# A change to a kernel

A Trainium2 kernel in Tile. Each change is traced through the code before it is run; then its result is given, and at the end why.

## The inputs

From the reference program:

~~~python
D_MODEL = 1024
BATCH = 1
SEQ = 512
DEPTH = 2
MEM_LEN = 256
MIX_WIDTH = D_MODEL
A_WIDTH = MIX_WIDTH // 2
HGRN_HEAD_DIM = 128
HGRN_HEADS = A_WIDTH // HGRN_HEAD_DIM
HGRN_CHUNK = 64
B_WIDTH = MIX_WIDTH - A_WIDTH
CONV_WIDTH = 31
C_WIDTH = MIX_WIDTH // 2
MOBA_HEAD_DIM = 64
MOBA_HEADS = C_WIDTH // MOBA_HEAD_DIM
MOBA_BLOCK = 256
MOBA_TOPK = 3
MOBA_QCHUNK = 64
D_WIDTH = MIX_WIDTH - C_WIDTH
SGU_CHUNK = 128
SGU_GROUPS = 4
SGU_GROUP_DIM = D_WIDTH // SGU_GROUPS
XA_HEADS = 4
XA_HEAD_DIM = D_MODEL // XA_HEADS
FFN_HIDDEN = ((-(-8 * D_MODEL // 3) + 255) // 256) * 256
EVEN_IN = 4 * A_WIDTH + 2 * B_WIDTH
ODD_IN = 3 * C_WIDTH + 2 * D_WIDTH
N_EVEN = (DEPTH + 1) // 2
N_ODD = DEPTH // 2
EPS = 1e-6
kernel_name = 'hybrid_hgrn2_conv_moba_sgu_trunk'
_first_inputs = setup_inputs
_narrow_inputs = setup_inputs
~~~

The reference program's inputs, by name, type and shape:

~~~text
x: float32 [1, 512, 1024]
mem: float32 [1, 256, 1024]
norm_mix: float32 [2, 1024]
norm_xattn: float32 [2, 1024]
norm_ffn: float32 [2, 1024]
mem_norm: float32 [1024]
final_norm: float32 [1024]
w_in_ab: float32 [1, 1024, 3072]
w_out_ab: float32 [1, 1024, 1024]
hgrn_lower_bounds: float32 [3, 512]
hgrn_out_norm: float32 [1, 512]
conv_dw_w: float32 [1, 31, 512]
conv_dw_b: float32 [1, 512]
conv_ln_g: float32 [1, 512]
conv_ln_b: float32 [1, 512]
w_in_cd: float32 [1, 1024, 2560]
w_out_cd: float32 [1, 1024, 1024]
sgu_ln_g: float32 [1, 512]
sgu_ln_b: float32 [1, 512]
sgu_w: float32 [1, 4, 128, 128]
sgu_b: float32 [1, 4, 128]
xa_wq: float32 [2, 1024, 1024]
xa_wkv: float32 [2, 1024, 2048]
xa_wo: float32 [2, 1024, 1024]
ffn_w_in: float32 [2, 1024, 5632]
ffn_w_out: float32 [2, 2816, 1024]
~~~

## The kernel

This version passes the check below. Parts that the changes do not touch are left out, as marked.

~~~python
from contextlib import ExitStack
import concourse.bass as bass
import concourse.tile as tile
from concourse import mybir
from concourse.masks import make_identity
from concourse._compat import with_exitstack
F32 = mybir.dt.float32
F32R = mybir.dt.float32r
I32 = mybir.dt.int32
AF = mybir.ActivationFunctionType
ALU = mybir.AluOpType
AX = mybir.AxisListType
P = 128
D = 1024
KT = D // P
T = 512
NT = T // P
MEM = 256
FH = 2816
HT = FH // P
EPS = 1e-6
NEG = -3.0e38
SLOTS = 68
class Trunk:
    def __init__(self, ctx, tc, a, out):
        self.tc, self.nc, self.a, self.out = tc, tc.nc, a, out
        self.n = 0
        pool = lambda name, bufs, **k: ctx.enter_context(tc.tile_pool(name=name, bufs=bufs, **k))
        self.const = pool("const", 1)
        self.resid = pool("resid", 1)
        self.big = pool("big", SLOTS)
        self.wraw = pool("wraw", 5)
        self.wsplit = pool("wsplit", 3)
        self.small = pool("small", 6)
        self.acc = pool("acc", 4, space=bass.MemoryType.PSUM)
        self.aux = pool("aux", 4, space=bass.MemoryType.PSUM)
    def uid(self, s):
        self.n += 1
        return f"{s}_{self.n}"
    def t(self, s, dt=F32):
        return self.big.tile([P, T], dt, tag="b", name=self.uid(s))
    def pair(self, s):
        return self.t(s + "h", F32R), self.t(s + "l", F32R)
    def pacc(self, s="acc"):
        return self.acc.tile([P, 512], F32, tag="acc", name=self.uid(s))
    def paux(self, s="aux"):
        return self.aux.tile([P, 512], F32, tag="aux", name=self.uid(s))
    def sm(self, s, n, dt=F32):
        return self.small.tile([P, n], dt, tag=f"s{n}", name=self.uid(s))
    def mm3(self, out, lhs, rhs, start, stop):
        seq = ((lhs[0], rhs[0]), (lhs[0], rhs[1]), (lhs[1], rhs[0]))
        for i, (w, x) in enumerate(seq):
            self.nc.tensor.matmul(out, lhsT=w, rhs=x, start=start and i == 0, stop=stop and i == 2,
                                  skip_group_check=True)
    def mm(self, out, lhs, rhs, start=True, stop=True):
        self.nc.tensor.matmul(out, lhsT=lhs, rhs=rhs, start=start, stop=stop, skip_group_check=True)
    def split(self, src, hi, lo):
        self.nc.scalar.activation(hi, src, AF.Copy)
        self.nc.vector.tensor_sub(lo, src, hi.bitcast(F32))
    def unit(self, w, k0, nk, c0, nc_):
        nc = self.nc
        raw = self.wraw.tile([P, nk, nc_], F32, tag="wr", name=self.uid("wr"))
        nc.sync.dma_start(raw, w[k0 * P:(k0 + nk) * P, c0:c0 + nc_].rearrange("(k p) c -> p k c", p=P))
        hi = self.wsplit.tile([P, nk, nc_], F32R, tag="wh", name=self.uid("wh"))
        lo = self.wsplit.tile([P, nk, nc_], F32R, tag="wl", name=self.uid("wl"))
        self.split(raw, hi, lo)
        return hi, lo
    def proj_t(self, w, c0, acts, n=T, k0=0, order=None):
        accs = [self.pacc("pt") for _ in range(2)]
        ks = order or list(range(len(acts)))
        groups = [ks[i:i + 4] for i in range(0, len(ks), 4)]
        for gi, g in enumerate(groups):
            hi, lo = self.unit(w, k0 + g[0], len(g), c0, 256)
            for m in range(2):
                for i, k in enumerate(g):
                    s = slice(m * P, (m + 1) * P)
                    self.mm3(accs[m][:, :n], (hi[:, i, s], lo[:, i, s]), acts[k],
                             start=gi == 0 and i == 0,
                             stop=gi == len(groups) - 1 and i == len(g) - 1)
        return accs
    def proj_tok(self, w, c0, acts, nt=NT):
        accs = [self.pacc("pk") for _ in range(nt)]
        for u in range(len(acts) // 2):
            hi, lo = self.unit(w, 2 * u, 2, c0, 512)
            for t in range(nt):
                s = slice(t * P, (t + 1) * P)
                for i in range(2):
                    xh, xl = acts[2 * u + i]
                    self.mm3(accs[t], (xh[:, s], xl[:, s]), (hi[:, i], lo[:, i]),
                             start=u == 0 and i == 0, stop=u == len(acts) // 2 - 1 and i == 1)
        return accs
    def constants(self):
        nc, a, c = self.nc, self.a, self.const
        self.ident = c.tile([P, P], F32, name="ident")
        make_identity(nc, self.ident)
        rows = c.tile([P, P], F32, name="vec_rows")
        nc.vector.memset(rows, 0.0)
        self.col = {}
        at = 0
        for name, v in (("mix0", a["norm_mix"][0]), ("mix1", a["norm_mix"][1]),
                        ("xa0", a["norm_xattn"][0]), ("xa1", a["norm_xattn"][1]),
                        ("ffn0", a["norm_ffn"][0]), ("ffn1", a["norm_ffn"][1]),
                        ("mem", a["mem_norm"]), ("final", a["final_norm"]),
                        ("onorm", a["hgrn_out_norm"][0]), ("cb", a["conv_dw_b"][0]),
                        ("cg", a["conv_ln_g"][0]), ("cbeta", a["conv_ln_b"][0])):
            n = v.shape[0] // P
            nc.scalar.dma_start(rows[at:at + n], v.rearrange("(k p) -> k p", p=P))
            self.col[name] = at
            at += n
        vecs = c.tile([P, P], F32, name="vecs")
        ps = self.paux("vec")
        nc.tensor.transpose(ps[:, :P], rows, self.ident)
        nc.vector.tensor_copy(vecs, ps[:, :P])
        self.vecs = vecs
        crow = c.tile([P, P], F32, name="conv_rows")
        nc.vector.memset(crow, 0.0)
        nc.scalar.dma_start(crow[:124], a["conv_dw_w"][0].rearrange("k (i p) -> (k i) p", p=P))
        self.cw = c.tile([P, P], F32, name="cw")
        ps = self.paux("cvec")
        nc.tensor.transpose(ps[:, :P], crow, self.ident)
        nc.vector.tensor_copy(self.cw, ps[:, :P])
        def ones(name, v, n):
            o = c.tile([P, n], F32, name=name)
            nc.vector.memset(o, v)
            return o
        self.o1024 = ones("o1024", 1.0 / 1024, 1)
        self.o512 = ones("o512", 1.0 / 512, P)
        self.o128 = ones("o128", 1.0 / 128, 1)
        self.mhalf = ones("mhalf", -0.5, 4)
    def vcol(self, name, k):
        i = self.col[name] + k
        return self.vecs[:, i:i + 1]
    def hgrn_constants(self):
        nc, c, a = self.nc, self.const, self.a
        self.tri = c.tile([P, 4, P], F32, name="tri")
# ... lines 136 to 139 left out
        self.rev = c.tile([P, P], F32, name="rev")
# ... lines 141 to 160 left out
    def tok_rstd(self, ms, n, s):
# ... lines 162 to 164 left out
        return r
    def spread(self, r, n=NT):
        ps = self.paux("spread")
        for t in range(n):
# ... lines 169 to 171 left out
        ps = self.paux("cst")
# ... lines 173 to 177 left out
        hi, lo = self.pair("xg")
        gc = self.vcol(g, k)
        nc.scalar.activation(hi, src, AF.Copy, scale=gc)
        nc.vector.scalar_tensor_tensor(lo, src, gc, hi.bitcast(F32), op0=ALU.mult, op1=ALU.subtract)
# ... lines 182 to 192 left out
    def new_x(self):
        self.xg = [None] * KT
        self.ssum = None
    def x_norm(self):
        ps = self.colsum_tok(self.ssum, self.o1024)
# ... lines 198 to 202 left out
    def load_x(self):
# ... lines 204 to 206 left out
        for t in range(NT):
            xt = self.wraw.tile([P, D], F32, tag="wr", name=self.uid("xin"))
# ... lines 209 to 212 left out
        for k in range(KT):
# ... lines 214 to 216 left out
            xk = self.resid.tile([P, T], F32, name=f"x{k}", tag=f"x{k}")
            nc.vector.tensor_copy(xk, ps)
            self.x.append(xk)
            self.x_part(k, xk, "mix0")
    def out_proj(self, w, acts, g, order=None, k0=0, partial=False):
        nc = self.nc
        if not partial:
            self.new_x()
        for mp in range(KT // 2):
            accs = self.proj_t(w, mp * 256, acts, order=order, k0=k0)
            for i in range(2):
                k = 2 * mp + i
                nc.vector.tensor_add(self.x[k], self.x[k], accs[i])
                if not partial:
                    if g is not None:
                        self.x_part(k, self.x[k], g)
                    else:
                        self.square(k, self.x[k])
                        self.final_part(k)
    def mem_kv(self, l):
        nc = self.nc
        mem, w = self.a["mem"][0], self.a["xa_wkv"][l]
        nm = MEM // P
        min_, ms = [], self.sm("mss", 4)
        for t in range(nm):
            mt = self.wraw.tile([P, D], F32, tag="wr", name=self.uid("min"))
            nc.sync.dma_start(mt, mem[t * P:(t + 1) * P])
            for h in range(2):
                junk = self.t("junk")
                nc.scalar.activation(junk, mt[:, h * 512:(h + 1) * 512], AF.Square,
                                     accum_out=ms[:, 2 * t + h:2 * t + h + 1])
            min_.append(mt)
        mt2 = self.sm("mt2", 2)
        for t in range(nm):
            nc.vector.tensor_add(mt2[:, t:t + 1], ms[:, 2 * t:2 * t + 1], ms[:, 2 * t + 1:2 * t + 2])
        nc.vector.tensor_scalar(mt2, mt2, 1.0 / D, None, op0=ALU.mult)
        rm = self.tok_rstd(mt2, nm, "mr")
        rmb = self.t("rmb")
        nc.vector.tensor_copy(rmb[:, :MEM], self.spread(rm, nm)[:, :MEM])
        acts = []
        for kp in range(KT // 2):
            ps = self.paux("mt")
            for i in range(2):
                for t in range(nm):
                    k = 2 * kp + i
                    nc.tensor.transpose(ps[:, i * MEM + t * P:i * MEM + (t + 1) * P],
                                        min_[t][:, k * P:(k + 1) * P], self.ident)
            hi, lo = self.pair("mg")
            for i in range(2):
                s = slice(i * MEM, (i + 1) * MEM)
                gc = self.vcol("mem", 2 * kp + i)
                nc.scalar.activation(hi[:, s], ps[:, s], AF.Copy, scale=gc)
                nc.vector.scalar_tensor_tensor(lo[:, s], ps[:, s], gc, hi[:, s].bitcast(F32),
                                               op0=ALU.mult, op1=ALU.subtract)
                acts.append((hi[:, s], lo[:, s]))
        kT = []
        for hp in range(KT // 2):
            accs = self.proj_t(w, hp * 256, acts, n=MEM)
            hi, lo = self.pair("kT")
            f = self.t("kf")
            for i in range(2):
                s = slice(i * MEM, (i + 1) * MEM)
                nc.vector.tensor_mul(f[:, s], accs[i][:, :MEM], rmb[:, :MEM])
                self.split(f[:, s], hi[:, s], lo[:, s])
                kT.append((hi[:, s], lo[:, s]))
        v = [[None] * 2 for _ in range(nm)]
        for half in range(2):
            accs = self.proj_tok(w, D + half * 512, acts, nt=nm)
            for t in range(nm):
                hi, lo = self.pair("vx")
                nc.scalar.activation(hi, accs[t], AF.Copy, scale=rm[:, t:t + 1])
                nc.vector.scalar_tensor_tensor(lo, accs[t], rm[:, t:t + 1], hi.bitcast(F32),
                                               op0=ALU.mult, op1=ALU.subtract)
                v[t][half] = (hi, lo)
        self.kv = kT, v
    def cross(self, l):
        nc = self.nc
        wq, wo = self.a["xa_wq"][l], self.a["xa_wo"][l]
        kT, v = self.kv
        nm = MEM // P
        o = [None] * KT
        for h in range(4):
            accs = self.proj_t(wq, h * 256, self.xg)
            q = []
            for i in range(2):
                hi, lo = self.pair("q")
                self.split(accs[i], hi, lo)
                q.append((hi, lo))
            if h == 0:
                self.x_norm()
                rs, nrs = self.sm("rs", 4), self.sm("nrs", 4)
                nc.vector.tensor_scalar(rs, self.r, 1.0 / 16, None, op0=ALU.mult)
                nc.vector.tensor_scalar(nrs, self.r, -1.0 / 16, None, op0=ALU.mult)
            pt = [self.paux("pt") for _ in range(nm)]
            for tp in range(NT // 2):
                ps = self.paux("sc")
                for i in range(2):
                    ts = slice((2 * tp + i) * P, (2 * tp + i + 1) * P)
                    for k in range(2):
                        self.mm3(ps[:, i * MEM:(i + 1) * MEM], (q[k][0][:, ts], q[k][1][:, ts]), kT[2 * h + k],
                                 start=k == 0, stop=k == 1)
                mx, nb, su, ri = (self.sm(s, 2) for s in ("mx", "nb", "su", "ri"))
                nc.vector.reduce_max(mx, ps.rearrange("p (a b) -> p a b", a=2), axis=AX.X)
                nc.vector.tensor_mul(nb, mx, nrs[:, 2 * tp:2 * tp + 2])
                p = self.t("p")
                for i in range(2):
                    s = slice(i * MEM, (i + 1) * MEM)
                    nc.scalar.activation(p[:, s], ps[:, s], AF.Exp, bias=nb[:, i:i + 1],
                                         scale=rs[:, 2 * tp + i:2 * tp + i + 1], accum_out=su[:, i:i + 1])
                nc.vector.reciprocal(ri, su)
                for i in range(2):
                    s = slice(i * MEM, (i + 1) * MEM)
                    nc.gpsimd.tensor_scalar(p[:, s], p[:, s], ri[:, i:i + 1], 1.0, op0=ALU.mult, op1=ALU.mult)
                    for m in range(nm):
                        t = 2 * tp + i
                        nc.tensor.transpose(pt[m][:, t * P:(t + 1) * P],
                                            p[:, i * MEM + m * P:i * MEM + (m + 1) * P], self.ident)
            pT = []
            for m in range(nm):
                hi, lo = self.pair("pT")
                self.split(pt[m], hi, lo)
                pT.append((hi, lo))
            for e in range(2):
                ac = self.pacc("xo")
                c = h * 256 + e * P
                half, cs = c // 512, slice(c % 512, c % 512 + P)
                for m in range(nm):
                    self.mm3(ac, (v[m][half][0][:, cs], v[m][half][1][:, cs]), pT[m], start=m == 0, stop=m == nm - 1)
                hi, lo = self.pair("o")
                self.split(ac, hi, lo)
                o[2 * h + e] = (hi, lo)
        self.out_proj(wo, o, f"ffn{l}")
    def ffn(self, l):
        nc = self.nc
        wi, wo = self.a["ffn_w_in"][l], self.a["ffn_w_out"][l]
        xg = self.xg
        j0 = 0
        for part, nj in enumerate((12, 10)):
# ... lines 355 to 373 left out
            last = part == 1
            g = ("mix1" if l == 0 else None) if last else None
            self.out_proj(wo, h, g, k0=j0, partial=not last)
            j0 += nj
    def conv(self, i, c):
        nc = self.nc
        o = self.t("cv")
        wk = lambda k: self.cw[:, 4 * k + i:4 * k + i + 1]
        nc.vector.tensor_scalar(o, c, wk(30), self.vcol("cb", i), op0=ALU.mult, op1=ALU.add)
        for s in range(1, 31):
            nc.vector.scalar_tensor_tensor(o[:, s:], c[:, :T - s], wk(30 - s), o[:, s:],
                                           op0=ALU.mult, op1=ALU.add)
        return o
    def conv_norm(self, cv):
        nc = self.nc
        cs = self.t("cs")
        nc.gpsimd.tensor_add(cs, cv[0], cv[1])
        for i in (2, 3):
            nc.gpsimd.tensor_add(cs, cs, cv[i])
        mu = self.paux("mu")
        self.mm(mu, self.o512, cs)
        for i in range(4):
            nc.vector.tensor_sub(cv[i], cv[i], mu)
            sq = cs if i == 0 else self.t("csq")
            nc.scalar.activation(sq, cv[i], AF.Square)
            if i:
                nc.gpsimd.tensor_add(cs, cs, sq)
        ps = self.colsum_tok(cs, self.o512[:, :1])
        r = self.tok_rstd(ps[:, :NT], NT, "cn")
        rb = self.spread(r)
        out = []
        for i in range(4):
            nc.vector.tensor_mul(cv[i], cv[i], rb)
            nc.scalar.activation(cv[i], cv[i], AF.Silu, scale=self.vcol("cg", i), bias=self.vcol("cbeta", i))
            hi, lo = self.pair("ob")
            self.split(cv[i], hi, lo)
            out.append((hi, lo))
        return out
    def hgrn_head(self, h, q, sg, lnf, kf, kd, v):
        nc = self.nc
        hs = slice(h * P, (h + 1) * P)
        ps = self.paux("cum")
        for t in range(NT):
            self.mm(ps[:, t * P:(t + 1) * P], lnf[t][:, hs], self.tri[:, 0])
        ep, en = self.t("ep"), self.t("en")
        nc.scalar.activation(ep, ps, AF.Exp)
        nc.scalar.activation(en, ps, AF.Exp, scale=-1.0)
        ps = self.paux("kfT")
        for t in range(NT):
            nc.tensor.transpose(ps[:, t * P:(t + 1) * P], kf[t][:, hs], self.ident)
        nc.vector.tensor_mul(en, ps, en)
        nc.vector.tensor_mul(q, q, ep)
        ps = self.paux("att")
        for t in range(NT):
            s = slice(t * P, (t + 1) * P)
            self.mm(ps[:, s], en[:, s], q[:, s])
        am = self.t("am")
        nc.gpsimd.memset(am, 0.0)
        nc.vector.copy_predicated(am, self.tri.rearrange("p a b -> p (a b)").bitcast(I32), ps)
        st = [self.t("st") for _ in range(2)]
        prev = None
        for n in range(7):
            if n % 4 == 0:
                ps = self.paux("kv")
            half = slice(64 * (n % 2), 64 * (n % 2) + 64)
            kvs = ps[:, (n % 4) * P:(n % 4 + 1) * P]
            self.mm(kvs, kd[n // 2][half, hs], v[n // 2][half, hs])
            new = st[n // 4][:, (n % 4) * P:(n % 4 + 1) * P]
            if prev is None:
                nc.vector.tensor_copy(new, kvs)
            else:
                nc.vector.scalar_tensor_tensor(new, prev, ep[:, n * 64 + 63:n * 64 + 64], kvs,
                                               op0=ALU.mult, op1=ALU.add)
            prev = new
        po = self.paux("po")
        for t in range(NT):
            s = slice(t * P, (t + 1) * P)
            self.mm(po[:, s], v[t][:, hs], am[:, s], start=t == 0, stop=False)
        for n in range(1, 8):
            m = n - 1
            self.mm(po[:, n * 64:(n + 1) * 64], st[m // 4][:, (m % 4) * P:(m % 4 + 1) * P],
                    q[:, n * 64:(n + 1) * 64], start=False, stop=n == 7)
        sq = self.t("hsq")
        nc.scalar.activation(sq, po, AF.Square)
        o = self.t("ho")
        nc.vector.scalar_tensor_tensor(o, po, self.vcol("onorm", h), sg, op0=ALU.mult, op1=ALU.mult)
        r = self.tok_rstd(self.colsum_tok(sq, self.o128)[:, :NT], NT, "hn")
        nc.vector.tensor_mul(o, o, self.spread(r))
        hi, lo = self.pair("oa")
        self.split(o, hi, lo)
        return hi, lo
    def mixer0(self):
        nc = self.nc
        w = self.a["w_in_ab"][0]
        xg = self.xg
        cv = []
        for cp in range(2):
            bb = self.proj_t(w, 2560 + cp * 256, xg)
            if cp == 0:
                self.x_norm()
                self.x_norm_bc()
# ... lines 475 to 480 left out
            for i in range(2):
                c = self.t("c")
                nc.vector.tensor_mul(c, aa[i], self.rb)
                nc.vector.tensor_mul(c, c, s[i])
                cv.append(c)
        ff = self.proj_tok(w, 512, xg)
        lnf, kf, kd, v = [], [], [], []
        for t in range(NT):
            f, ln = self.t("f"), self.t("lnf")
            nc.scalar.activation(f, ff[t], AF.Sigmoid, scale=self.r[:, t:t + 1])
            nc.vector.tensor_mul(f, f, self.oml)
# ... lines 492 to 501 left out
        for t in range(NT):
            ps = self.paux("rev")
            self.mm(ps, self.rev, lnf[t])
            k = self.t("kd")
            nc.scalar.activation(k, ps, AF.Exp)
            nc.vector.tensor_mul(k, k, kf[t])
            kd.append(k)
        o = [None] * KT
        cvo = []
        for hp in range(2):
            gg = self.proj_t(w, 1536 + hp * 256, xg)
            sg = []
            for i in range(2):
                g = self.t("sg")
# ... lines 516 to 519 left out
            for i in range(2):
                q = self.t("hq")
                nc.vector.tensor_mul(q, qq[i], self.rb)
                nc.scalar.activation(q, q, AF.Silu)
                h = 2 * hp + i
                o[h] = self.hgrn_head(h, q, sg[i], lnf, kf, kd, v)
                cvo.append(self.conv(h, cv[h]))
        self.mem_kv(0)
        o[4:] = self.conv_norm(cvo)
        self.out_proj(self.a["w_out_ab"][0], o, "xa0", order=[4, 5, 6, 7, 0, 1, 2, 3])
    def moba_head(self, h, q, k, vz, rs, nrs, ac):
        nc = self.nc
        hs = slice((h % 2) * 64, (h % 2) * 64 + 64)
        qh, ql = q[h // 2]
        kh, kl = k[h // 2]
        p = []
        for t in range(NT):
            n = (t + 1) * P
            w = max(n, 256)
            ts = slice(t * P, n)
            ps = self.paux("ms")
            self.mm3(ps[:, :w], (qh[hs, ts], ql[hs, ts]), (kh[hs, :w], kl[hs, :w]), True, True)
            nc.vector.tensor_add(ps[:, ts], ps[:, ts], self.causal)
            mx, nb, su, ri = (self.sm(s, 1) for s in ("mmx", "mnb", "msu", "mri"))
            nc.vector.reduce_max(mx, ps[:, :n], axis=AX.X)
            nc.vector.tensor_mul(nb, mx, nrs[:, t:t + 1])
            pt = self.t("mp")
            nc.scalar.activation(pt[:, :n], ps[:, :n], AF.Exp, bias=nb, scale=rs[:, t:t + 1], accum_out=su)
            nc.vector.reciprocal(ri, su)
            nc.gpsimd.tensor_scalar(pt[:, :n], pt[:, :n], ri, 1.0, op0=ALU.mult, op1=ALU.mult)
            p.append(pt)
        where = {0: (0, 0), 1: (1, 0), 3: (1, 384), 2: (2, 0)}
        banks = [self.paux("mt") for _ in range(3)]
        for j in (0, 1, 3, 2):
            b, c = where[j]
            for t in range(j, NT):
                nc.tensor.transpose(banks[b][:, c + (t - j) * P:c + (t - j + 1) * P],
                                    p[t][:, j * P:(j + 1) * P], self.ident)
        pT = []
        for b, n in enumerate((512, 512, 256)):
            hi, lo = self.pair("mpT")
            self.split(banks[b][:, :n], hi[:, :n], lo[:, :n])
            pT.append((hi, lo))
        vs = slice((h % 4) * P, (h % 4 + 1) * P)
        for j in (0, 1, 2, 3):
            b, c = where[j]
            n = T - j * P
            vh, vl = vz[j]
            self.mm3(ac[:, j * P:], (vh[:, vs], vl[:, vs]), (pT[b][0][:, c:c + n], pT[b][1][:, c:c + n]),
                     start=h % 2 == 0 and j == 0, stop=h % 2 == 1 and j == 3)
    def mixer1(self):
        nc, a, c = self.nc, self.a, self.const
        w = a["w_in_cd"][0]
        xg = self.xg
        self.causal = c.tile([P, P], F32, name="causal")
# ... lines 575 to 577 left out
        lng, lnb, sbb, ws = self.t("lng"), self.t("lnb"), self.t("sbb"), self.t("ws")
# ... lines 579 to 585 left out
        ps = self.paux("wst")
        for g in range(4):
            nc.tensor.transpose(ps[:, g * P:(g + 1) * P], ws[:, g * P:(g + 1) * P], self.ident)
        wsT = self.t("wsT")
        nc.vector.tensor_copy(wsT, ps)
        q, k = [], []
        for pp in range(2):
            kk = self.proj_t(w, 512 + pp * 256, xg)
            if pp == 0:
                self.x_norm()
                self.x_norm_bc()
                rs, nrs = self.sm("mrs", 4), self.sm("mnrs", 4)
                nc.vector.tensor_scalar(rs, self.r, 0.125, None, op0=ALU.mult)
                nc.vector.tensor_scalar(nrs, self.r, -0.125, None, op0=ALU.mult)
            for i in range(2):
                f = self.t("mk")
                nc.vector.tensor_mul(f, kk[i], self.rb)
                hi, lo = self.pair("mkk")
                self.split(f, hi, lo)
                k.append((hi, lo))
            qq = self.proj_t(w, pp * 256, xg)
            for i in range(2):
                hi, lo = self.pair("mq")
                self.split(qq[i], hi, lo)
                q.append((hi, lo))
        vv = self.proj_tok(w, 1024, xg)
        v = []
        for t in range(NT):
            f = self.t("mv")
            nc.scalar.activation(f, vv[t], AF.Copy, scale=self.r[:, t:t + 1])
            v.append(f)
        o = [None] * KT
        def pad_v(half):
            vz = []
            for t in range(NT):
                pr = self.pair("vz")
                for x in pr:
                    nc.gpsimd.memset(x.bitcast(F32), 0.0)
                view = [bass.AP(tensor=x.tensor, offset=x.offset, ap=[x.ap[0], [256, 2], [192, 2], [1, 64]])
                        for x in pr]
                fs = v[t][:, half * 256:(half + 1) * 256].rearrange("p (a b c) -> p a b c", a=2, b=2)
                nc.scalar.activation(view[0], fs, AF.Copy)
                nc.vector.tensor_sub(view[1], fs, view[0].bitcast(F32))
                vz.append(pr)
            return vz
        def heads(hp, vz):
            ac = self.pacc("mo")
            for h in (2 * hp, 2 * hp + 1):
                self.moba_head(h, q, k, vz, rs, nrs, ac)
            hi, lo = self.pair("oc")
            self.split(ac, hi, lo)
            o[hp] = (hi, lo)
        vz = pad_v(0)
        heads(0, vz)
        zz = self.proj_tok(w, 2048, xg)
        zn = []
        for t in range(NT):
            z = self.t("z")
            nc.scalar.activation(z, zz[t], AF.Gelu, scale=self.r[:, t:t + 1])
            zn.append(z)
        for t in range(NT):
# ... lines 647 to 654 left out
            for g in range(4):
                nc.vector.tensor_scalar(z[:, g * P:(g + 1) * P], z[:, g * P:(g + 1) * P], mv[:, 2 * g:2 * g + 1],
                                        rz[:, g:g + 1], op0=ALU.subtract, op1=ALU.mult)
            nc.vector.tensor_mul(z, z, lng)
            nc.vector.tensor_add(z, z, lnb)
        heads(1, vz)
        for up in range(2):
            uu = self.proj_t(w, 1536 + up * 256, xg)
            for i in range(2):
                g = 2 * up + i
                u = self.t("u")
                nc.vector.tensor_mul(u, uu[i], self.rb)
                nc.scalar.activation(u, u, AF.Gelu)
                ps = self.paux("mix")
                for t in range(NT):
                    self.mm(ps[:, t * P:(t + 1) * P], zn[t][:, g * P:(g + 1) * P], wsT[:, g * P:(g + 1) * P])
                m = self.t("m")
                nc.vector.tensor_add(m.rearrange("p (a b) -> p a b", a=4), ps.rearrange("p (a b) -> p a b", a=4),
                                     sbb[:, None, g * P:(g + 1) * P].to_broadcast([P, 4, P]))
                nc.vector.tensor_mul(m, m, u)
                hi, lo = self.pair("od")
                self.split(m, hi, lo)
                o[4 + g] = (hi, lo)
            if up == 0:
                vz = pad_v(1)
            heads(2 + up, vz)
        self.mem_kv(1)
        self.out_proj(a["w_out_cd"][0], o, "xa1", order=[4, 5, 6, 7, 0, 1, 2, 3])
    def final_part(self, k):
        nc = self.nc
        if k == 0:
            self.y = [[self.t("y") for _ in range(2)] for _ in range(NT)]
        f = self.t("fx")
        nc.vector.tensor_scalar(f, self.x[k], self.vcol("final", k), None, op0=ALU.mult)
        ps = self.paux("yt")
        for t in range(NT):
            nc.tensor.transpose(ps[:, t * P:(t + 1) * P], f[:, t * P:(t + 1) * P], self.ident)
        for t in range(NT):
            eng = nc.scalar.copy if t % 2 else nc.vector.tensor_copy
            eng(self.y[t][k // 4][:, (k % 4) * P:(k % 4 + 1) * P], ps[:, t * P:(t + 1) * P])
    def finish(self):
        nc = self.nc
        self.x_norm()
        for t in range(NT):
            for h in range(2):
# ... lines 700 to 702 left out
                else:
                    nc.vector.tensor_scalar(y, y, self.r[:, t:t + 1], None, op0=ALU.mult)
                nc.sync.dma_start(self.out[0][t * P:(t + 1) * P, h * 512:(h + 1) * 512], y)
    def run(self):
        self.constants()
        self.load_x()
        self.mixer0()
        self.cross(0)
# ... lines 711 to 718 left out
_INS = ['x', 'mem', 'norm_mix', 'norm_xattn', 'norm_ffn', 'mem_norm', 'final_norm', 'w_in_ab', 'w_out_ab',
        'hgrn_lower_bounds', 'hgrn_out_norm', 'conv_dw_w', 'conv_dw_b', 'conv_ln_g', 'conv_ln_b', 'w_in_cd',
        'w_out_cd', 'sgu_ln_g', 'sgu_ln_b', 'sgu_w', 'sgu_b', 'xa_wq', 'xa_wkv', 'xa_wo', 'ffn_w_in', 'ffn_w_out']
def kernel(**inputs):
# ... lines 723 to 729 left out
    for name in _INS:
        a = _np.ascontiguousarray(inputs[name])
        arrays[f"in_{name}_dram"] = a
        args[name] = nc.dram_tensor(f"in_{name}_dram", a.shape, _mybir.dt.from_np(a.dtype), kind="ExternalInput").ap()
    out = nc.dram_tensor("out_0_dram", (1, T, D), _mybir.dt.float32, kind="ExternalOutput").ap()
# ... lines 735 to 739 left out
~~~

## The check

Each version is built for the chip and then run in the instruction-level simulator with its race detector on. The run must end, and the outputs must be finite and agree with the reference within bounds. A version can fail by a data race, a semaphore race, a deadlock, NaN or inf, wrong values, a read of memory that it has not written, or a refusal by the build. The simulator fills memory that was never written with NaN and refuses most reads of bytes that still belong to an earlier tile. Tile gives a tile its slot at its first write; tiles of one tag take their slots in the order in which the code first writes them, while other ready work may be reordered; a deadlock over slots is found when the kernel is built.

## Change 1, to the kernel above

~~~diff
--- before.py
+++ after.py
@@ -25,6 +25,7 @@
     def __init__(self, ctx, tc, a, out):
         self.tc, self.nc, self.a, self.out = tc, tc.nc, a, out
         self.n = 0
+        self.streams = []
         pool = lambda name, bufs, **k: ctx.enter_context(tc.tile_pool(name=name, bufs=bufs, **k))
         self.const = pool("const", 1)
         self.resid = pool("resid", 1)
@@ -47,6 +48,20 @@
         return self.aux.tile([P, 512], F32, tag="aux", name=self.uid(s))
     def sm(self, s, n, dt=F32):
         return self.small.tile([P, n], dt, tag=f"s{n}", name=self.uid(s))
+    def weave(self, stream):
+        self.streams.append([stream, 0])
+    def tick(self):
+        for s in list(self.streams):
+            if s[1]:
+                s[1] -= 1
+                continue
+            try:
+                s[1] = next(s[0]) or 0
+            except StopIteration:
+                self.streams.remove(s)
+    def drain(self):
+        while self.streams:
+            self.tick()
     def mm3(self, out, lhs, rhs, start, stop):
         seq = ((lhs[0], rhs[0]), (lhs[0], rhs[1]), (lhs[1], rhs[0]))
         for i, (w, x) in enumerate(seq):
@@ -65,18 +80,26 @@
         lo = self.wsplit.tile([P, nk, nc_], F32R, tag="wl", name=self.uid("wl"))
         self.split(raw, hi, lo)
         return hi, lo
-    def proj_t(self, w, c0, acts, n=T, k0=0, order=None):
-        accs = [self.pacc("pt") for _ in range(2)]
+    def proj_t(self, w, c0, acts, n=T, k0=0, order=None, accs=None, stop=True):
+        begin = accs is None
+        if begin:
+            accs = [self.pacc("pt") for _ in range(2)]
         ks = order or list(range(len(acts)))
-        groups = [ks[i:i + 4] for i in range(0, len(ks), 4)]
+        groups = []
+        for k in ks:
+            if groups and len(groups[-1]) < 4 and groups[-1][-1] == k - 1:
+                groups[-1].append(k)
+            else:
+                groups.append([k])
         for gi, g in enumerate(groups):
             hi, lo = self.unit(w, k0 + g[0], len(g), c0, 256)
             for m in range(2):
                 for i, k in enumerate(g):
                     s = slice(m * P, (m + 1) * P)
                     self.mm3(accs[m][:, :n], (hi[:, i, s], lo[:, i, s]), acts[k],
-                             start=gi == 0 and i == 0,
-                             stop=gi == len(groups) - 1 and i == len(g) - 1)
+                             start=begin and gi == 0 and i == 0,
+                             stop=stop and gi == len(groups) - 1 and i == len(g) - 1)
+                self.tick()
         return accs
     def proj_tok(self, w, c0, acts, nt=NT):
         accs = [self.pacc("pk") for _ in range(nt)]
@@ -88,6 +111,8 @@
                     xh, xl = acts[2 * u + i]
                     self.mm3(accs[t], (xh[:, s], xl[:, s]), (hi[:, i], lo[:, i]),
                              start=u == 0 and i == 0, stop=u == len(acts) // 2 - 1 and i == 1)
+                if t % 2:
+                    self.tick()
         return accs
     def constants(self):
         nc, a, c = self.nc, self.a, self.const
@@ -218,12 +243,12 @@
             nc.vector.tensor_copy(xk, ps)
             self.x.append(xk)
             self.x_part(k, xk, "mix0")
-    def out_proj(self, w, acts, g, order=None, k0=0, partial=False):
+    def out_proj(self, w, acts, g, order=None, k0=0, partial=False, late=None):
         nc = self.nc
         if not partial:
             self.new_x()
-        for mp in range(KT // 2):
-            accs = self.proj_t(w, mp * 256, acts, order=order, k0=k0)
+        ks = order or list(range(len(acts)))
+        def done(mp, accs):
             for i in range(2):
                 k = 2 * mp + i
                 nc.vector.tensor_add(self.x[k], self.x[k], accs[i])
@@ -233,6 +258,15 @@
                     else:
                         self.square(k, self.x[k])
                         self.final_part(k)
+        mps = list(range(KT // 2))
+        if late is not None:
+            first = [self.proj_t(w, mp * 256, acts, order=ks[:late], k0=k0, stop=False) for mp in mps[:2]]
+            self.drain()
+            for mp in mps[:2]:
+                done(mp, self.proj_t(w, mp * 256, acts, order=ks[late:], k0=k0, accs=first[mp]))
+            mps = mps[2:]
+        for mp in mps:
+            done(mp, self.proj_t(w, mp * 256, acts, order=ks, k0=k0))
     def mem_kv(self, l):
         nc = self.nc
         mem, w = self.a["mem"][0], self.a["xa_wkv"][l]
@@ -289,11 +323,59 @@
                                                op0=ALU.mult, op1=ALU.subtract)
                 v[t][half] = (hi, lo)
         self.kv = kT, v
-    def cross(self, l):
-        nc = self.nc
-        wq, wo = self.a["xa_wq"][l], self.a["xa_wo"][l]
+    def cross_head(self, h, q, rs, nrs, o):
+        nc = self.nc
         kT, v = self.kv
         nm = MEM // P
+        ps = []
+        for tp in range(NT // 2):
+            sc = self.paux("sc")
+            for i in range(2):
+                ts = slice((2 * tp + i) * P, (2 * tp + i + 1) * P)
+                for k in range(2):
+                    self.mm3(sc[:, i * MEM:(i + 1) * MEM], (q[k][0][:, ts], q[k][1][:, ts]), kT[2 * h + k],
+                             start=k == 0, stop=k == 1)
+            mx, nb, su, ri = (self.sm(s, 2) for s in ("mx", "nb", "su", "ri"))
+            nc.vector.reduce_max(mx, sc.rearrange("p (a b) -> p a b", a=2), axis=AX.X)
+            nc.vector.tensor_mul(nb, mx, nrs[:, 2 * tp:2 * tp + 2])
+            p = self.t("p")
+            for i in range(2):
+                s = slice(i * MEM, (i + 1) * MEM)
+                nc.scalar.activation(p[:, s], sc[:, s], AF.Exp, bias=nb[:, i:i + 1],
+                                     scale=rs[:, 2 * tp + i:2 * tp + i + 1], accum_out=su[:, i:i + 1])
+            nc.vector.reciprocal(ri, su)
+            for i in range(2):
+                s = slice(i * MEM, (i + 1) * MEM)
+                nc.gpsimd.tensor_scalar(p[:, s], p[:, s], ri[:, i:i + 1], 1.0, op0=ALU.mult, op1=ALU.mult)
+            ps.append(p)
+            yield tp
+        pt = [self.paux("pt") for _ in range(nm)]
+        for tp in range(NT // 2):
+            for i in range(2):
+                for m in range(nm):
+                    t = 2 * tp + i
+                    nc.tensor.transpose(pt[m][:, t * P:(t + 1) * P],
+                                        ps[tp][:, i * MEM + m * P:i * MEM + (m + 1) * P], self.ident)
+            yield 0
+        pT = []
+        for m in range(nm):
+            hi, lo = self.pair("pT")
+            self.split(pt[m], hi, lo)
+            pT.append((hi, lo))
+        yield 0
+        for e in range(2):
+            ac = self.paux("xo")
+            c = h * 256 + e * P
+            half, cs = c // 512, slice(c % 512, c % 512 + P)
+            for m in range(nm):
+                self.mm3(ac, (v[m][half][0][:, cs], v[m][half][1][:, cs]), pT[m], start=m == 0, stop=m == nm - 1)
+            hi, lo = self.pair("o")
+            self.split(ac, hi, lo)
+            o[2 * h + e] = (hi, lo)
+            yield 0
+    def cross(self, l):
+        nc = self.nc
+        wq, wo = self.a["xa_wq"][l], self.a["xa_wo"][l]
         o = [None] * KT
         for h in range(4):
             accs = self.proj_t(wq, h * 256, self.xg)
@@ -307,45 +389,8 @@
                 rs, nrs = self.sm("rs", 4), self.sm("nrs", 4)
                 nc.vector.tensor_scalar(rs, self.r, 1.0 / 16, None, op0=ALU.mult)
                 nc.vector.tensor_scalar(nrs, self.r, -1.0 / 16, None, op0=ALU.mult)
-            pt = [self.paux("pt") for _ in range(nm)]
-            for tp in range(NT // 2):
-                ps = self.paux("sc")
-                for i in range(2):
-                    ts = slice((2 * tp + i) * P, (2 * tp + i + 1) * P)
-                    for k in range(2):
-                        self.mm3(ps[:, i * MEM:(i + 1) * MEM], (q[k][0][:, ts], q[k][1][:, ts]), kT[2 * h + k],
-                                 start=k == 0, stop=k == 1)
-                mx, nb, su, ri = (self.sm(s, 2) for s in ("mx", "nb", "su", "ri"))
-                nc.vector.reduce_max(mx, ps.rearrange("p (a b) -> p a b", a=2), axis=AX.X)
-                nc.vector.tensor_mul(nb, mx, nrs[:, 2 * tp:2 * tp + 2])
-                p = self.t("p")
-                for i in range(2):
-                    s = slice(i * MEM, (i + 1) * MEM)
-                    nc.scalar.activation(p[:, s], ps[:, s], AF.Exp, bias=nb[:, i:i + 1],
-                                         scale=rs[:, 2 * tp + i:2 * tp + i + 1], accum_out=su[:, i:i + 1])
-                nc.vector.reciprocal(ri, su)
-                for i in range(2):
-                    s = slice(i * MEM, (i + 1) * MEM)
-                    nc.gpsimd.tensor_scalar(p[:, s], p[:, s], ri[:, i:i + 1], 1.0, op0=ALU.mult, op1=ALU.mult)
-                    for m in range(nm):
-                        t = 2 * tp + i
-                        nc.tensor.transpose(pt[m][:, t * P:(t + 1) * P],
-                                            p[:, i * MEM + m * P:i * MEM + (m + 1) * P], self.ident)
-            pT = []
-            for m in range(nm):
-                hi, lo = self.pair("pT")
-                self.split(pt[m], hi, lo)
-                pT.append((hi, lo))
-            for e in range(2):
-                ac = self.pacc("xo")
-                c = h * 256 + e * P
-                half, cs = c // 512, slice(c % 512, c % 512 + P)
-                for m in range(nm):
-                    self.mm3(ac, (v[m][half][0][:, cs], v[m][half][1][:, cs]), pT[m], start=m == 0, stop=m == nm - 1)
-                hi, lo = self.pair("o")
-                self.split(ac, hi, lo)
-                o[2 * h + e] = (hi, lo)
-        self.out_proj(wo, o, f"ffn{l}")
+            self.weave(self.cross_head(h, q, rs, nrs, o))
+        self.out_proj(wo, o, f"ffn{l}", late=4)
     def ffn(self, l):
         nc = self.nc
         wi, wo = self.a["ffn_w_in"][l], self.a["ffn_w_out"][l]
@@ -375,7 +420,7 @@
             g = ("mix1" if l == 0 else None) if last else None
             self.out_proj(wo, h, g, k0=j0, partial=not last)
             j0 += nj
-    def conv(self, i, c):
+    def conv(self, i, c, out):
         nc = self.nc
         o = self.t("cv")
         wk = lambda k: self.cw[:, 4 * k + i:4 * k + i + 1]
@@ -383,7 +428,14 @@
         for s in range(1, 31):
             nc.vector.scalar_tensor_tensor(o[:, s:], c[:, :T - s], wk(30 - s), o[:, s:],
                                            op0=ALU.mult, op1=ALU.add)
-        return o
+            if s % 2 == 0:
+                yield 0
+        out[i] = o
+    def convs(self, c, out):
+        for i in range(4):
+            while c[i] is None:
+                yield 0
+            yield from self.conv(i, c[i], out)
     def conv_norm(self, cv):
         nc = self.nc
         cs = self.t("cs")
@@ -409,31 +461,27 @@
             self.split(cv[i], hi, lo)
             out.append((hi, lo))
         return out
-    def hgrn_head(self, h, q, sg, lnf, kf, kd, v):
+    def hgrn_head(self, h, q, sg, lnf, kf, kd, v, out):
         nc = self.nc
         hs = slice(h * P, (h + 1) * P)
         ps = self.paux("cum")
         for t in range(NT):
             self.mm(ps[:, t * P:(t + 1) * P], lnf[t][:, hs], self.tri[:, 0])
         ep, en = self.t("ep"), self.t("en")
+        nc.scalar.activation(en, ps, AF.Exp, scale=-1.0)
         nc.scalar.activation(ep, ps, AF.Exp)
-        nc.scalar.activation(en, ps, AF.Exp, scale=-1.0)
         ps = self.paux("kfT")
         for t in range(NT):
             nc.tensor.transpose(ps[:, t * P:(t + 1) * P], kf[t][:, hs], self.ident)
         nc.vector.tensor_mul(en, ps, en)
         nc.vector.tensor_mul(q, q, ep)
-        ps = self.paux("att")
-        for t in range(NT):
-            s = slice(t * P, (t + 1) * P)
-            self.mm(ps[:, s], en[:, s], q[:, s])
-        am = self.t("am")
-        nc.gpsimd.memset(am, 0.0)
-        nc.vector.copy_predicated(am, self.tri.rearrange("p a b -> p (a b)").bitcast(I32), ps)
+        yield 0
         st = [self.t("st") for _ in range(2)]
         prev = None
         for n in range(7):
             if n % 4 == 0:
+                if n:
+                    yield 0
                 ps = self.paux("kv")
             half = slice(64 * (n % 2), 64 * (n % 2) + 64)
             kvs = ps[:, (n % 4) * P:(n % 4 + 1) * P]
@@ -445,6 +493,15 @@
                 nc.vector.scalar_tensor_tensor(new, prev, ep[:, n * 64 + 63:n * 64 + 64], kvs,
                                                op0=ALU.mult, op1=ALU.add)
             prev = new
+        yield 1
+        ps = self.paux("att")
+        for t in range(NT):
+            s = slice(t * P, (t + 1) * P)
+            self.mm(ps[:, s], en[:, s], q[:, s])
+        am = self.t("am")
+        nc.gpsimd.memset(am, 0.0)
+        nc.vector.copy_predicated(am, self.tri.rearrange("p a b -> p (a b)").bitcast(I32), ps)
+        yield 1
         po = self.paux("po")
         for t in range(NT):
             s = slice(t * P, (t + 1) * P)
@@ -457,16 +514,19 @@
         nc.scalar.activation(sq, po, AF.Square)
         o = self.t("ho")
         nc.vector.scalar_tensor_tensor(o, po, self.vcol("onorm", h), sg, op0=ALU.mult, op1=ALU.mult)
+        yield 1
         r = self.tok_rstd(self.colsum_tok(sq, self.o128)[:, :NT], NT, "hn")
+        yield 1
         nc.vector.tensor_mul(o, o, self.spread(r))
         hi, lo = self.pair("oa")
         self.split(o, hi, lo)
-        return hi, lo
+        out[h] = (hi, lo)
     def mixer0(self):
         nc = self.nc
         w = self.a["w_in_ab"][0]
         xg = self.xg
-        cv = []
+        cv, cvo = [None] * 4, [None] * 4
+        self.weave(self.convs(cv, cvo))
         for cp in range(2):
             bb = self.proj_t(w, 2560 + cp * 256, xg)
             if cp == 0:
@@ -482,7 +542,7 @@
                 c = self.t("c")
                 nc.vector.tensor_mul(c, aa[i], self.rb)
                 nc.vector.tensor_mul(c, c, s[i])
-                cv.append(c)
+                cv[2 * cp + i] = c
         ff = self.proj_tok(w, 512, xg)
         lnf, kf, kd, v = [], [], [], []
         for t in range(NT):
@@ -507,7 +567,6 @@
             nc.vector.tensor_mul(k, k, kf[t])
             kd.append(k)
         o = [None] * KT
-        cvo = []
         for hp in range(2):
             gg = self.proj_t(w, 1536 + hp * 256, xg)
             sg = []
@@ -522,9 +581,9 @@
                 nc.vector.tensor_mul(q, qq[i], self.rb)
                 nc.scalar.activation(q, q, AF.Silu)
                 h = 2 * hp + i
-                o[h] = self.hgrn_head(h, q, sg[i], lnf, kf, kd, v)
-                cvo.append(self.conv(h, cv[h]))
+                self.weave(self.hgrn_head(h, q, sg[i], lnf, kf, kd, v, o))
         self.mem_kv(0)
+        self.drain()
         o[4:] = self.conv_norm(cvo)
         self.out_proj(self.a["w_out_ab"][0], o, "xa0", order=[4, 5, 6, 7, 0, 1, 2, 3])
     def moba_head(self, h, q, k, vz, rs, nrs, ac):
@@ -548,18 +607,24 @@
             nc.vector.reciprocal(ri, su)
             nc.gpsimd.tensor_scalar(pt[:, :n], pt[:, :n], ri, 1.0, op0=ALU.mult, op1=ALU.mult)
             p.append(pt)
+            if t % 2:
+                yield 0
+        yield 1
         where = {0: (0, 0), 1: (1, 0), 3: (1, 384), 2: (2, 0)}
-        banks = [self.paux("mt") for _ in range(3)]
-        for j in (0, 1, 3, 2):
-            b, c = where[j]
-            for t in range(j, NT):
-                nc.tensor.transpose(banks[b][:, c + (t - j) * P:c + (t - j + 1) * P],
-                                    p[t][:, j * P:(j + 1) * P], self.ident)
         pT = []
-        for b, n in enumerate((512, 512, 256)):
+        for b, js in enumerate(((0,), (1, 3), (2,))):
+            ps = self.paux("mt")
+            n = 0
+            for j in js:
+                c = where[j][1]
+                for t in range(j, NT):
+                    nc.tensor.transpose(ps[:, c + (t - j) * P:c + (t - j + 1) * P],
+                                        p[t][:, j * P:(j + 1) * P], self.ident)
+                n = c + (NT - j) * P
             hi, lo = self.pair("mpT")
-            self.split(banks[b][:, :n], hi[:, :n], lo[:, :n])
+            self.split(ps[:, :n], hi[:, :n], lo[:, :n])
             pT.append((hi, lo))
+            yield 0
         vs = slice((h % 4) * P, (h % 4 + 1) * P)
         for j in (0, 1, 2, 3):
             b, c = where[j]
@@ -567,6 +632,34 @@
             vh, vl = vz[j]
             self.mm3(ac[:, j * P:], (vh[:, vs], vl[:, vs]), (pT[b][0][:, c:c + n], pT[b][1][:, c:c + n]),
                      start=h % 2 == 0 and j == 0, stop=h % 2 == 1 and j == 3)
+        yield 0
+    def moba(self, q, k, v, rs, nrs, o):
+        for hp in range(4):
+            while q[hp] is None:
+                yield 0
+            if hp % 2 == 0:
+                vz = self.pad_v(v, hp // 2)
+                yield 0
+            ac = self.pacc("mo")
+            for h in (2 * hp, 2 * hp + 1):
+                yield from self.moba_head(h, q, k, vz, rs, nrs, ac)
+            hi, lo = self.pair("oc")
+            self.split(ac, hi, lo)
+            o[hp] = (hi, lo)
+    def pad_v(self, v, half):
+        nc = self.nc
+        vz = []
+        for t in range(NT):
+            pr = self.pair("vz")
+            for x in pr:
+                nc.gpsimd.memset(x.bitcast(F32), 0.0)
+            view = [bass.AP(tensor=x.tensor, offset=x.offset, ap=[x.ap[0], [256, 2], [192, 2], [1, 64]])
+                    for x in pr]
+            fs = v[t][:, half * 256:(half + 1) * 256].rearrange("p (a b c) -> p a b c", a=2, b=2)
+            nc.scalar.activation(view[0], fs, AF.Copy)
+            nc.vector.tensor_sub(view[1], fs, view[0].bitcast(F32))
+            vz.append(pr)
+        return vz
     def mixer1(self):
         nc, a, c = self.nc, self.a, self.const
         w = a["w_in_cd"][0]
@@ -588,55 +681,39 @@
             nc.tensor.transpose(ps[:, g * P:(g + 1) * P], ws[:, g * P:(g + 1) * P], self.ident)
         wsT = self.t("wsT")
         nc.vector.tensor_copy(wsT, ps)
-        q, k = [], []
-        for pp in range(2):
+        q, k = [None] * 4, [None] * 4
+        o = [None] * KT
+        def keys(pp):
             kk = self.proj_t(w, 512 + pp * 256, xg)
             if pp == 0:
                 self.x_norm()
                 self.x_norm_bc()
-                rs, nrs = self.sm("mrs", 4), self.sm("mnrs", 4)
-                nc.vector.tensor_scalar(rs, self.r, 0.125, None, op0=ALU.mult)
-                nc.vector.tensor_scalar(nrs, self.r, -0.125, None, op0=ALU.mult)
             for i in range(2):
                 f = self.t("mk")
                 nc.vector.tensor_mul(f, kk[i], self.rb)
                 hi, lo = self.pair("mkk")
                 self.split(f, hi, lo)
-                k.append((hi, lo))
+                k[2 * pp + i] = (hi, lo)
+        def queries(pp):
             qq = self.proj_t(w, pp * 256, xg)
             for i in range(2):
                 hi, lo = self.pair("mq")
                 self.split(qq[i], hi, lo)
-                q.append((hi, lo))
+                q[2 * pp + i] = (hi, lo)
+        keys(0)
+        rs, nrs = self.sm("mrs", 4), self.sm("mnrs", 4)
+        nc.vector.tensor_scalar(rs, self.r, 0.125, None, op0=ALU.mult)
+        nc.vector.tensor_scalar(nrs, self.r, -0.125, None, op0=ALU.mult)
         vv = self.proj_tok(w, 1024, xg)
         v = []
         for t in range(NT):
             f = self.t("mv")
             nc.scalar.activation(f, vv[t], AF.Copy, scale=self.r[:, t:t + 1])
             v.append(f)
-        o = [None] * KT
-        def pad_v(half):
-            vz = []
-            for t in range(NT):
-                pr = self.pair("vz")
-                for x in pr:
-                    nc.gpsimd.memset(x.bitcast(F32), 0.0)
-                view = [bass.AP(tensor=x.tensor, offset=x.offset, ap=[x.ap[0], [256, 2], [192, 2], [1, 64]])
-                        for x in pr]
-                fs = v[t][:, half * 256:(half + 1) * 256].rearrange("p (a b c) -> p a b c", a=2, b=2)
-                nc.scalar.activation(view[0], fs, AF.Copy)
-                nc.vector.tensor_sub(view[1], fs, view[0].bitcast(F32))
-                vz.append(pr)
-            return vz
-        def heads(hp, vz):
-            ac = self.pacc("mo")
-            for h in (2 * hp, 2 * hp + 1):
-                self.moba_head(h, q, k, vz, rs, nrs, ac)
-            hi, lo = self.pair("oc")
-            self.split(ac, hi, lo)
-            o[hp] = (hi, lo)
-        vz = pad_v(0)
-        heads(0, vz)
+        queries(0)
+        self.weave(self.moba(q, k, v, rs, nrs, o))
+        keys(1)
+        queries(1)
         zz = self.proj_tok(w, 2048, xg)
         zn = []
         for t in range(NT):
@@ -657,29 +734,26 @@
                                         rz[:, g:g + 1], op0=ALU.subtract, op1=ALU.mult)
             nc.vector.tensor_mul(z, z, lng)
             nc.vector.tensor_add(z, z, lnb)
-        heads(1, vz)
+        def gate(g, u):
+            ps = self.paux("mix")
+            for t in range(NT):
+                self.mm(ps[:, t * P:(t + 1) * P], zn[t][:, g * P:(g + 1) * P], wsT[:, g * P:(g + 1) * P])
+            m = self.t("m")
+            nc.vector.tensor_add(m.rearrange("p (a b) -> p a b", a=4), ps.rearrange("p (a b) -> p a b", a=4),
+                                 sbb[:, None, g * P:(g + 1) * P].to_broadcast([P, 4, P]))
+            nc.vector.tensor_mul(m, m, u)
+            hi, lo = self.pair("od")
+            self.split(m, hi, lo)
+            o[4 + g] = (hi, lo)
         for up in range(2):
             uu = self.proj_t(w, 1536 + up * 256, xg)
             for i in range(2):
-                g = 2 * up + i
                 u = self.t("u")
                 nc.vector.tensor_mul(u, uu[i], self.rb)
                 nc.scalar.activation(u, u, AF.Gelu)
-                ps = self.paux("mix")
-                for t in range(NT):
-                    self.mm(ps[:, t * P:(t + 1) * P], zn[t][:, g * P:(g + 1) * P], wsT[:, g * P:(g + 1) * P])
-                m = self.t("m")
-                nc.vector.tensor_add(m.rearrange("p (a b) -> p a b", a=4), ps.rearrange("p (a b) -> p a b", a=4),
-                                     sbb[:, None, g * P:(g + 1) * P].to_broadcast([P, 4, P]))
-                nc.vector.tensor_mul(m, m, u)
-                hi, lo = self.pair("od")
-                self.split(m, hi, lo)
-                o[4 + g] = (hi, lo)
-            if up == 0:
-                vz = pad_v(1)
-            heads(2 + up, vz)
+                gate(2 * up + i, u)
         self.mem_kv(1)
-        self.out_proj(a["w_out_cd"][0], o, "xa1", order=[4, 5, 6, 7, 0, 1, 2, 3])
+        self.out_proj(a["w_out_cd"][0], o, "xa1", order=[4, 5, 6, 7, 0, 1, 2, 3], late=4)
     def final_part(self, k):
         nc = self.nc
         if k == 0:
@@ -704,6 +778,9 @@
                     nc.vector.tensor_scalar(y, y, self.r[:, t:t + 1], None, op0=ALU.mult)
                 nc.sync.dma_start(self.out[0][t * P:(t + 1) * P, h * 512:(h + 1) * 512], y)
     def run(self):
+        with self.tc.manual_schedule(engines={self.nc.tensor.engine}):
+            self.trunk()
+    def trunk(self):
         self.constants()
         self.load_x()
         self.mixer0()
~~~

### Trace

1. The hunks, in order.
- `weave`, `tick`, `drain`: generators advanced one step per `tick`; a yielded n skips n ticks.
- `proj_t`: optional `accs`/`stop`, grouping by consecutive k, one tick per (group, m), so 4 ticks for 8 acts. Tag "acc", 4 slots.
- `proj_tok`: a tick after t=1 and t=3 of each u, so 8 ticks for nt=4.
- `out_proj`: `late` opens two `proj_t` (four "acc" tiles), drains, then finishes them.
- `cross_head`: now a generator; `xo` moves from "acc" to "aux"; `cross` uses `late=4`.
- `conv`/`convs`, `hgrn_head`: generators; tags "b" and "aux"; `mixer0` drains before `conv_norm`.
- `moba_head`, `moba`: generators; `pad_v`: a plain method that `moba` calls; `ac = self.pacc("mo")` is held across yields.
- `mixer1`: order keys(0), v, queries(0), weave, keys(1), queries(1), zz; `late=4`.
- `run`: TensorE under `manual_schedule`.

2. Grouping and flags in `proj_t`. `order=[4,5,6,7,0,1,2,3]` gives [4..7], [0..3], since 7 is not 0-1. For 12 acts the groups are 4,4,4, and for 10 acts 4,4,2. With `late`, the first call has `begin` true and `stop=False`; the second has `begin` false, so no second `start` clears the bits. Each acc tile fills a bank of its own. The flags are sound.

3. `mixer0` streams. `conv` and `convs` use no PSUM. In `hgrn_head`, does any "aux" tile cross a yield with readers still unwritten? `cum`, `kfT`, each `kv` and `att` are written and read inside one segment. `po` is read by `sq` and `o` before `yield 1`. `r` crosses one yield, but it comes from `tok_rstd`, which is partly left out. `drain()` fills `cvo` and `o[0..3]` before they are used. No cycle shows in the printed lines of this layer.

4. Is `o[k]` set when `cross` reads it? A head's ticks from its weave: 1 tp0, 2 tp1 (yields 1), 3 skipped, 4 and 5 transposes, 6 `pT` split, 7 e=0, 8 e=1.
- Head 0 is woven after projection 0 and ends during projection h=2 (global ticks 1–8).
- Head 1 ends at global tick 12, inside projection h=3.
- `ks[:4]` needs o[0..3], which belong to heads 0 and 1, and both are set.
- Heads 2 and 3 finish in the 4 early ticks plus `drain()`.

5. "aux" in `cross`. Heads are 4 ticks apart. Head h holds `pt[0..1]` over its ticks 4–6, while head h+1 is at its ticks 1–2 and writes `sc`, which is read within its segment. At most two tiles are held across a yield, plus one transient: 3 of 4 slots. Because `xo` left "acc", the four open accumulators of `late` do not block the drain. This closes.

6. The `moba` stream by tick, counted from the weave. q[0] and q[1] are set by `queries(0)`.
- Tick 1: `pad_v(v, 0)`.
- Head 0: tick 2 runs t=0,1; tick 3 runs t=2,3; tick 4 is `yield 1`; tick 5 is skipped; ticks 6, 7, 8 fill the three banks; tick 9 runs the `mm3(ac[:, j * P:], ...)` loop, the first write of `ac`.
- Head 1 takes ticks 10–17, with its matmuls into `ac` at tick 17.
- Tick 18: `self.split(ac, hi, lo)`, the readers that release `ac`.

So `ac` for hp=0 owns an "acc" slot from tick 9 to tick 18. k[0] and q[0] are set before use. hp=1 starts at tick 18, long after `keys(1)` and `queries(1)`.

7. The main line by tick. `keys(1)` gives ticks 1–4 and `queries(1)` ticks 5–8. Their accumulators are read right after each call. `zz = self.proj_tok(w, 2048, xg)` takes four "acc" tiles:
- u=0: t=0 first-writes `accs[0]`, t=1 first-writes `accs[1]`.
- Tick 9 follows `if t % 2`, and first-writes `ac`.
- t=2 first-writes `accs[2]`, t=3 first-writes `accs[3]`.

That makes five tiles of tag "acc" against `pool("acc", 4, ...)`. The left-out lines 575–585 precede the weave and cannot shift this count.

8. Can a slot come free for `accs[3]`? Tiles of one tag are first written in code order, so `accs[0]`, `accs[1]`, `ac` and `accs[2]` take the four slots first.
- `accs[0..2]` are released by `nc.scalar.activation(z, zz[t], AF.Gelu, ...)`, after their matmuls for u=1..3. In the code these follow the u=0, t=3 matmul.
- `ac` is released at tick 18. `zz` supplies only ticks 9–16, so head 1's matmuls at tick 17 and the split at tick 18 are written inside the `uu` projection, after all of `zz`.
- With TensorE held to written order, the u=0, t=3 matmul waits for a slot, and every matmul that leads to a release stands behind it. That is a cycle.

9. Does the finding depend on what `manual_schedule` does? Its body is not printed, so suppose TensorE work may still be reordered. `accs[0..2]` need weight units u=1, 2 and 3. Tags "wh" and "wl" have 3 slots. Unit 0 stays held by the blocked t=3 matmuls, units 1 and 2 take the other two slots, and both are also read by t=3's later matmuls, which follow the blocked first write. Unit 3 gets no slot, so `accs[0..2]` never finish on that path. The remaining exit is head 1 running ahead and freeing `ac`; its "aux" and "b" tiles up to tick 16 do not depend on `zz`. `split(ac)` writes an "oc" pair of tag "b" at tick 18, whose first write follows the four `z` tiles in code order. `z` for t=0 needs `zz[0]` finished, which needs unit 3. The cycle holds under reordering as well.

10. A second place of the same kind. After `pad_v` and before the end, the stream needs about 2 + 4×16 ticks. `zz` ends at 16, the two `uu` give 17–24, `mem_kv(1)` gives 16 + 8 ticks (25–48), and the early `late` projections give 49–52. The stream is then in hp=2 or 3, and `drain()` must write a new "mo" tile while `first` holds four "acc" tiles that need o[0..3]. This is another slot cycle, met later than step 8.

11. Remaining checks. In `moba_head`, n works out to 512, then 384 → 384+128 = 512, then 256, matching the old (512, 512, 256). No new operand puts GpSimd on PSUM: its `tensor_scalar` and `memset` touch "b" tiles only. Peak use of the 68 "b" slots rises in both mixers, but left-out lines keep the total from being formed. A shortage there would be a slot deadlock as well.

12. Weighing. The certain fault is the fifth live "acc" tile at tick 9 of `mixer1`, with a release chain that passes through the blocked matmul under either reading of the schedule. The `late` drain in `mixer1` repeats it. A deadlock over slots is found when the kernel is built, before any race or value could show. The forecast is a deadlock reported at build.

Verdict before the run: it deadlocks (chance of passing: 3 in 100).

### Result

The version deadlocked.

~~~text
DeadlockException: Deadlock detected!
Tile wh_1191_6524 (needed by I-6526, InstActivation from kernel.py::73) is waiting for a slot of tag 'wh' of pool 'wsplit' (bufs=3); all of that tag's slots are held by wh_1155_6353, wh_1170_6425, wh_1185_6485.
Tile min_1304_6955 (needed by I-6956, InstDMACopy from kernel.py::277) is waiting for a slot of tag 'wr' of pool 'wraw' (bufs=5); all of that tag's slots are held by wr_1190_6522, wr_1233_6670, wr_1251_6747, wr_1278_6839, wr_1284_6878.
Tile pk_1153_6350 (needed by I-6387, InstMatmult from kernel.py::68) is waiting for a slot of tag 'acc' of pool 'acc' (bufs=4); all of that tag's slots are held by mo_1095_6149, pk_1150_6347, pk_1151_6348, pk_1152_6349.
If the tiles on a line above must be live at the same time, raise bufs= for their tag or give some of them another tag.
  line 812, in kernel: with _tile.TileContext(nc) as tc:
~~~

## Trying a fix

Steps 7 to 10 found it: `pk_1153` is `accs[3]`, and tag 'acc' (bufs=4) is held by `mo_1095` and `pk_1150` to `pk_1152`; the `wh` line is step 9's. The accumulator held across yields must leave "acc", as `xo` did; this also frees the `late` drain.

~~~diff
--- before.py
+++ after.py
@@ -641,5 +641,5 @@
                 vz = self.pad_v(v, hp // 2)
                 yield 0
-            ac = self.pacc("mo")
+            ac = self.paux("mo")
             for h in (2 * hp, 2 * hp + 1):
                 yield from self.moba_head(h, q, k, vz, rs, nrs, ac)
~~~

With `ac` in "aux", no woven stream needs an "acc" slot, so `zz` and the `late` pair have all four. In `moba` one "aux" tile is held across yields; `ms`, `mt`, `mix` and the `mem_kv` tiles are read before the next tick, leaving three slots. The risk is the "b" total: about 63 of 68 from printed lines during `zz` and `uu`, with left-out lines uncounted. A pass is likely. Chance of passing: 85 in 100.

The patched version passed the check.

The check passes, which bears out the cause for `zz`; step 10's later cycle never came up by itself, and the patched version was not run on a chip. The patch cures the fault and keeps the weave; it gives up one of four "aux" slots while `ac` lives. "Must leave" is too strong: finishing `ac` before `zz` opens its tiles would also break the `zz` cycle. The "b" estimate of 63 remains a count of printed lines.

## Why change 1 failed

A tile keeps its slot from its first write to its last use, and tiles of one tag are first written in code order. A tile held across yields therefore counts against the main line's tiles of its tag, and when the slots run out, the release of at least one holder must not wait, even through other work, for the blocked write.

Before the change, `heads` wrote the split of `ac` before the next projection's first matmul, so the release of `ac` needed nothing from that projection.

On a chip. The build stops while the instructions are being ordered, so no program exists and nothing reaches a chip.

The trace in hindsight. Steps 6 to 9 decided it, and they hold. Step 10's second cycle was not reached; the patch removes it too, since `first` can hold four slots during `drain()` once `mo` has left "acc". Step 3 left `r` to the unprinted `tok_rstd`, step 9 did not see `manual_schedule`, and step 11 could not total the 68 "b" slots. The patched version differs by one line, and its pass shows that "b", `r` and the "aux" count of step 5 cause no deadlock in it. Step 11 is wrong in one detail: GpSimd's `tensor_scalar` also reads `ri`, a tile of the `small` pool, which is in SBUF too.

To carry over. When a generator interleaves work and holds a pool tile across a yield, count the ticks to its first write and its last use, and add it to the tiles of the same tag that the main line and the other generators keep open in that span. Where the sum exceeds `bufs`, check that some holder can be released without anything that waits for the blocked write.
